# Interleaving of the last two output-projection tiles with the start of the convolutional FFN: the step constant for one tile's features and the priority of the feature reloads

A Trainium2 kernel in Tile, reviewed for correctness before it was run.

## The reference

~~~python
import jax, jax.numpy as jnp
from jax import lax
import numpy as np
D_MODEL = 1024
BATCH = 1
SEQ = 128
DEPTH = 1
DEC_BATCH = 1
DEC_SEQ = 1024
PAST_LEN = 128
GRID_W = 64
MIX_WIDTH = D_MODEL
LRU_WIDTH = MIX_WIDTH // 2
LRU_BLOCKS = 8
LRU_BLOCK_W = LRU_WIDTH // LRU_BLOCKS
LRU_CONV_WIDTH = 4
LRU_CONV_PAD_LEFT = 2
LRU_C = 8.0
RET_WIDTH = MIX_WIDTH - LRU_WIDTH
RET_HEADS = 4
RET_HEAD_DIM = RET_WIDTH // RET_HEADS
RET_CHUNK = 128
IN_WIDTH = 2 * LRU_WIDTH + 4 * RET_WIDTH
FFN_HIDDEN = ((8 * D_MODEL // 3 + 127) // 128) * 128
FFN_CONV_WIDTH = 3
N_MOD = 6
EPS = 1e-6
kernel_name = 'hymba_rglru_retention_convffn_dit_step'
def _rmsnorm(x, w):
    x32 = x.astype(jnp.float32)
    y = x32 * lax.rsqrt(jnp.mean(x32 * x32, axis=-1, keepdims=True) + EPS)
    return (y * w.astype(jnp.float32)).astype(x.dtype)
def _group_norm_heads(o):
    mu = jnp.mean(o, axis=-1, keepdims=True)
    var = jnp.mean(jnp.square(o - mu), axis=-1, keepdims=True)
    return (o - mu) * lax.rsqrt(var + EPS)
def _modulation(cvec, w, b):
    return (jax.nn.silu(cvec) @ w + b)[:, None, :]
def _dwconv1d(x, w, b, pad_left):
    width = w.shape[0]
    t = x.shape[1]
    xp = jnp.pad(x, ((0, 0), (pad_left, width - 1 - pad_left), (0, 0)))
    return sum(xp[:, j:j + t] * w[j] for j in range(width)) + b
def _dwconv2d_grid(x, w, b):
    bsz, t, ch = x.shape
    rows = t // GRID_W
    g = x.reshape(bsz, rows, GRID_W, ch)
    y = lax.conv_general_dilated(g, w[:, :, None, :], (1, 1), 'SAME',
                                 dimension_numbers=('NHWC', 'HWIO', 'NHWC'),
                                 feature_group_count=ch)
    return y.reshape(bsz, t, ch) + b
def _linear_combine(e1, e2):
    a1, b1 = e1
    a2, b2 = e2
    return a1 * a2, a2 * b1 + b2
def _rglru_dir(x, w_a, b_a, w_x, b_x, lam, h0, reverse):
    bsz, t, wdt = x.shape
    xb = x.reshape(bsz, t, LRU_BLOCKS, LRU_BLOCK_W)
    r = jax.nn.sigmoid(jnp.einsum('btnc,ncd->btnd', xb, w_a).reshape(bsz, t, wdt) + b_a)
    i = jax.nn.sigmoid(jnp.einsum('btnc,ncd->btnd', xb, w_x).reshape(bsz, t, wdt) + b_x)
    log_a = -LRU_C * r * jax.nn.softplus(-lam.astype(jnp.float32))
    a = jnp.exp(log_a)
    u = jnp.sqrt(-jnp.expm1(2.0 * log_a)) * (i * x)
    edge = -1 if reverse else 0
    u = u.at[:, edge].add(a[:, edge] * h0)
    _, h = lax.associative_scan(_linear_combine, (a, u), axis=1, reverse=reverse)
    return h, h[:, edge]
def _retention_dir(q, k, v, log_gamma, s0):
    bsz, t, nh, dh = q.shape
    n = t // RET_CHUNK
    q = q.reshape(bsz, n, RET_CHUNK, nh, dh)
    k = k.reshape(bsz, n, RET_CHUNK, nh, dh)
    v = v.reshape(bsz, n, RET_CHUNK, nh, dh)
    pos = jnp.arange(RET_CHUNK, dtype=jnp.float32)
    rel = pos[:, None] - pos[None, :]
    lg = log_gamma[:, None, None]
    intra_decay = jnp.where(rel >= 0, jnp.exp(lg * jnp.maximum(rel, 0.0)), 0.0)
    scores = jnp.einsum('bnihd,bnjhd->bnhij', q, k) * intra_decay
    intra = jnp.einsum('bnhij,bnjhe->bnihe', scores, v)
    tail = jnp.exp(log_gamma[:, None] * (RET_CHUNK - 1 - pos))
    head = jnp.exp(log_gamma[:, None] * (pos + 1.0))
    chunk_kv = jnp.einsum('bnjhd,bnjhe,hj->nbhde', k, v, tail)
    g_chunk = jnp.exp(log_gamma * RET_CHUNK)[:, None, None]
    def step(s, kv):
        return g_chunk * s + kv, s
    s_final, s_before = lax.scan(step, s0, chunk_kv)
    cross = jnp.einsum('bnihd,nbhde,hi->bnihe', q, s_before, head)
    return (intra + cross).reshape(bsz, t, nh, dh), s_final
def _retention_bidir(q, k, v, lg_fw, lg_bw, s_fw, s_bw):
    o_fw, sf = _retention_dir(q, k, v, lg_fw, s_fw)
    o_bw, sb = _retention_dir(q[:, ::-1], k[:, ::-1], v[:, ::-1], lg_bw, s_bw)
    return o_fw + o_bw[:, ::-1], sf, sb
def _layer(x, mod, p, st, latent):
    bsz, t, _ = x.shape
    shift1, scale1, gate1, shift2, scale2, gate2 = jnp.split(mod, N_MOD, axis=-1)
    h = _rmsnorm(x, p['norm1_w']) * (1.0 + scale1) + shift1
    proj = h @ p['w_in']
    L, R = LRU_WIDTH, RET_WIDTH
    lru_x, lru_g, q, k, v, ret_g = jnp.split(
        proj, [L, 2 * L, 2 * L + R, 2 * L + 2 * R, 2 * L + 3 * R], axis=-1)
    xc = _dwconv1d(lru_x, p['lru_conv_w'], p['lru_conv_b'], LRU_CONV_PAD_LEFT).astype(jnp.float32)
    h_fw, s_lru_fw = _rglru_dir(xc, p['lru_wa_fw'], p['lru_ba_fw'], p['lru_wx_fw'], p['lru_bx_fw'],
                                p['lru_lambda_fw'], st[0], False)
    h_bw, s_lru_bw = _rglru_dir(xc, p['lru_wa_bw'], p['lru_ba_bw'], p['lru_wx_bw'], p['lru_bx_bw'],
                                p['lru_lambda_bw'], st[1], True)
    y_lru = (h_fw + h_bw).astype(x.dtype) * jax.nn.gelu(lru_g)
    qh = q.reshape(bsz, t, RET_HEADS, RET_HEAD_DIM).astype(jnp.float32)
    kh = k.reshape(bsz, t, RET_HEADS, RET_HEAD_DIM).astype(jnp.float32) * (RET_HEAD_DIM ** -0.5)
    vh = v.reshape(bsz, t, RET_HEADS, RET_HEAD_DIM).astype(jnp.float32)
    lg_fw = jax.nn.log_sigmoid(p['ret_decay_fw'].astype(jnp.float32))
    lg_bw = jax.nn.log_sigmoid(p['ret_decay_bw'].astype(jnp.float32))
    o, s_ret_fw, s_ret_bw = _retention_bidir(qh, kh, vh, lg_fw, lg_bw, st[2], st[3])
    o = _group_norm_heads(o).reshape(bsz, t, RET_WIDTH) * p['ret_gn_w'].astype(jnp.float32)
    y_ret = o.astype(x.dtype) * jax.nn.silu(ret_g)
    x = x + gate1 * (jnp.concatenate([y_lru, y_ret], axis=-1) @ p['w_out'])
    h = _rmsnorm(x, p['norm2_w']) * (1.0 + scale2) + shift2
    g = h @ p['ffn_w_gate']
    if latent:
        g = _dwconv2d_grid(g, p['ffn_conv_w'], p['ffn_conv_b'])
    else:
        g = _dwconv1d(g, p['ffn_conv_w'][1], p['ffn_conv_b'], 1)
    x = x + gate2 * ((jax.nn.gelu(g) * (h @ p['ffn_w_up'])) @ p['ffn_w_down'])
    finals = (s_lru_fw.astype(x.dtype), s_lru_bw.astype(x.dtype),
              s_ret_fw.astype(x.dtype), s_ret_bw.astype(x.dtype))
    return x, finals
def setup_inputs(seed: int = 0) -> dict:
    key = jax.random.key(seed)
    ks = iter(jax.random.split(key, 48))
    def nrm(shape, scale):
        return scale * jax.random.normal(next(ks), shape, jnp.float32)
    def lru_lambda():
        a = jax.random.uniform(next(ks), (DEPTH, LRU_WIDTH), jnp.float32, 0.9, 0.999)
        pr = a ** (1.0 / LRU_C)
        return jnp.log(pr) - jnp.log1p(-pr)
    ret_base = jnp.log(2.0 ** (5.0 + jnp.arange(RET_HEADS, dtype=jnp.float32)) - 1.0)
    return {
        'x_prompt': nrm((BATCH, SEQ, D_MODEL), 1.0),
        'x_sample': nrm((DEC_BATCH, DEC_SEQ, D_MODEL), 1.0),
        'state_lru_fw': nrm((DEC_BATCH, DEPTH, LRU_WIDTH), 0.5),
        'state_lru_bw': nrm((DEC_BATCH, DEPTH, LRU_WIDTH), 0.5),
        'state_ret_fw': nrm((DEC_BATCH, DEPTH, RET_HEADS, RET_HEAD_DIM, RET_HEAD_DIM), 0.3),
        'state_ret_bw': nrm((DEC_BATCH, DEPTH, RET_HEADS, RET_HEAD_DIM, RET_HEAD_DIM), 0.3),
        'c': nrm((DEC_BATCH, D_MODEL), 1.0),
        'c_ctx': nrm((D_MODEL,), 1.0),
        'norm1_w': 1.0 + nrm((DEPTH, D_MODEL), 0.02),
        'w_mod': nrm((DEPTH, D_MODEL, N_MOD * D_MODEL), 0.5 * D_MODEL ** -0.5),
        'b_mod': nrm((DEPTH, N_MOD * D_MODEL), 0.02),
        'w_in': nrm((DEPTH, D_MODEL, IN_WIDTH), D_MODEL ** -0.5),
        'lru_conv_w': nrm((DEPTH, LRU_CONV_WIDTH, LRU_WIDTH), LRU_CONV_WIDTH ** -0.5),
        'lru_conv_b': nrm((DEPTH, LRU_WIDTH), 0.02),
        'lru_wa_fw': nrm((DEPTH, LRU_BLOCKS, LRU_BLOCK_W, LRU_BLOCK_W), LRU_BLOCK_W ** -0.5),
        'lru_ba_fw': nrm((DEPTH, LRU_WIDTH), 0.02),
        'lru_wx_fw': nrm((DEPTH, LRU_BLOCKS, LRU_BLOCK_W, LRU_BLOCK_W), LRU_BLOCK_W ** -0.5),
        'lru_bx_fw': nrm((DEPTH, LRU_WIDTH), 0.02),
        'lru_lambda_fw': lru_lambda(),
        'lru_wa_bw': nrm((DEPTH, LRU_BLOCKS, LRU_BLOCK_W, LRU_BLOCK_W), LRU_BLOCK_W ** -0.5),
        'lru_ba_bw': nrm((DEPTH, LRU_WIDTH), 0.02),
        'lru_wx_bw': nrm((DEPTH, LRU_BLOCKS, LRU_BLOCK_W, LRU_BLOCK_W), LRU_BLOCK_W ** -0.5),
        'lru_bx_bw': nrm((DEPTH, LRU_WIDTH), 0.02),
        'lru_lambda_bw': lru_lambda(),
        'ret_decay_fw': ret_base[None, :] + nrm((DEPTH, RET_HEADS), 0.1),
        'ret_decay_bw': ret_base[None, :] + nrm((DEPTH, RET_HEADS), 0.1),
        'ret_gn_w': 1.0 + nrm((DEPTH, RET_WIDTH), 0.02),
        'w_out': nrm((DEPTH, MIX_WIDTH, D_MODEL), MIX_WIDTH ** -0.5),
        'norm2_w': 1.0 + nrm((DEPTH, D_MODEL), 0.02),
        'ffn_w_gate': nrm((DEPTH, D_MODEL, FFN_HIDDEN), D_MODEL ** -0.5),
        'ffn_w_up': nrm((DEPTH, D_MODEL, FFN_HIDDEN), D_MODEL ** -0.5),
        'ffn_conv_w': nrm((DEPTH, FFN_CONV_WIDTH, FFN_CONV_WIDTH, FFN_HIDDEN), 1.0 / FFN_CONV_WIDTH),
        'ffn_conv_b': nrm((DEPTH, FFN_HIDDEN), 0.02),
        'ffn_w_down': nrm((DEPTH, FFN_HIDDEN, D_MODEL), FFN_HIDDEN ** -0.5),
        'final_norm_w': 1.0 + nrm((D_MODEL,), 0.02),
    }
def reference(x_prompt, x_sample, state_lru_fw, state_lru_bw, state_ret_fw, state_ret_bw, c, c_ctx,
              norm1_w, w_mod, b_mod, w_in, lru_conv_w, lru_conv_b,
              lru_wa_fw, lru_ba_fw, lru_wx_fw, lru_bx_fw, lru_lambda_fw,
              lru_wa_bw, lru_ba_bw, lru_wx_bw, lru_bx_bw, lru_lambda_bw,
              ret_decay_fw, ret_decay_bw, ret_gn_w, w_out, norm2_w,
              ffn_w_gate, ffn_w_up, ffn_conv_w, ffn_conv_b, ffn_w_down, final_norm_w):
    x_p = x_prompt
    x_s = x_sample
    bp = x_prompt.shape[0]
    lru_fw_list, lru_bw_list, ret_fw_list, ret_bw_list = [], [], [], []
    for l in range(DEPTH):
        p = dict(norm1_w=norm1_w[l], w_in=w_in[l], lru_conv_w=lru_conv_w[l], lru_conv_b=lru_conv_b[l],
                 lru_wa_fw=lru_wa_fw[l], lru_ba_fw=lru_ba_fw[l], lru_wx_fw=lru_wx_fw[l],
                 lru_bx_fw=lru_bx_fw[l], lru_lambda_fw=lru_lambda_fw[l],
                 lru_wa_bw=lru_wa_bw[l], lru_ba_bw=lru_ba_bw[l], lru_wx_bw=lru_wx_bw[l],
                 lru_bx_bw=lru_bx_bw[l], lru_lambda_bw=lru_lambda_bw[l],
                 ret_decay_fw=ret_decay_fw[l], ret_decay_bw=ret_decay_bw[l], ret_gn_w=ret_gn_w[l],
                 w_out=w_out[l], norm2_w=norm2_w[l], ffn_w_gate=ffn_w_gate[l], ffn_w_up=ffn_w_up[l],
                 ffn_conv_w=ffn_conv_w[l], ffn_conv_b=ffn_conv_b[l], ffn_w_down=ffn_w_down[l])
        mod_ctx = _modulation(c_ctx[None, :], w_mod[l], b_mod[l])
        mod_lat = _modulation(c, w_mod[l], b_mod[l])
        init_ctx = (jnp.zeros((bp, LRU_WIDTH), jnp.float32),
                    jnp.zeros((bp, LRU_WIDTH), jnp.float32),
                    jnp.zeros((bp, RET_HEADS, RET_HEAD_DIM, RET_HEAD_DIM), jnp.float32),
                    jnp.zeros((bp, RET_HEADS, RET_HEAD_DIM, RET_HEAD_DIM), jnp.float32))
        x_p, finals = _layer(x_p, mod_ctx, p, init_ctx, False)
        lru_fw_list.append(finals[0])
        lru_bw_list.append(finals[1])
        ret_fw_list.append(finals[2])
        ret_bw_list.append(finals[3])
        init_lat = (state_lru_fw[:, l].astype(jnp.float32), state_lru_bw[:, l].astype(jnp.float32),
                    state_ret_fw[:, l].astype(jnp.float32), state_ret_bw[:, l].astype(jnp.float32))
        x_s, _ = _layer(x_s, mod_lat, p, init_lat, True)
    y_prompt = _rmsnorm(x_p, final_norm_w)
    y_sample = _rmsnorm(x_s, final_norm_w)
    new_lru_fw = jnp.stack(lru_fw_list, axis=1)
    new_lru_bw = jnp.stack(lru_bw_list, axis=1)
    new_ret_fw = jnp.stack(ret_fw_list, axis=1)
    new_ret_bw = jnp.stack(ret_bw_list, axis=1)
    return (y_prompt, y_sample, new_lru_fw, new_lru_bw, new_ret_fw, new_ret_bw)
_drawn_inputs = setup_inputs
def setup_inputs(seed=0):
    import zlib
    import numpy as np
    out = dict(_drawn_inputs(seed))
    spreads = {}
    factors = {'state_lru_fw': 3.687,
     'state_lru_bw': 4.741,
     'state_ret_fw': 8.0,
     'state_ret_bw': 8.0,
     'lru_ba_fw': 8.0,
     'lru_bx_fw': 7.458,
     'lru_ba_bw': 8.0,
     'lru_bx_bw': 8.0,
     'ret_gn_w': 22.82,
     'norm2_w': 8.0,
     'ffn_conv_b': 8.0,
     'final_norm_w': 8.025}
    for name, (base, spread) in spreads.items():
        noise = np.random.default_rng([zlib.crc32(name.encode()), seed]).standard_normal(out[name].shape)
        drawn = base * np.exp(spread * noise) if base else spread * noise
        out[name] = __import__('jax').numpy.asarray(drawn.astype(out[name].dtype))
    for name, factor in factors.items():
        out[name] = (out[name] * factor).astype(out[name].dtype)
    return out
~~~

## The kernel before

This version produced NaN or inf:

~~~text
NonfiniteError: hsc_75 has 131072 nan elements, 100%
~~~

Parts that the change does not touch are left out, as marked.

~~~python
import numpy as np
import concourse.bass as bass
import concourse.tile as tile
from concourse import mybir
F32 = mybir.dt.float32
F32R = mybir.dt.float32r
BF16 = mybir.dt.bfloat16
AF = mybir.ActivationFunctionType
ALU = mybir.AluOpType
MUL, ADD, SUB = ALU.mult, ALU.add, ALU.subtract
D = 1024
T = 1152
NB = 3
BW = 384
NT = 9
KD = 8
LW = 512
FH = 2816
NF = 22
EPS = 1e-6
U = T
HW = U + 16
EV, A0, AD, ND1, ND2, FK = 150, 3, 7, 4, 4, 6
P_N1, P_N2, P_CW, P_CB, P_GB, P_LAM, P_H0, P_GN = 0, 8, 16, 32, 36, 52, 385, 68
P_BM, P_FW, P_FB, P_NE, P_DL, P_C, P_BG = 72, 104, 302, 324, 352, 353, 369
NP = 393
SEQ = ('c1 m0 p0 x0 h0 m1 x1 h1 m2 x2 w1 c0 m3 x3 m4 x4 w2 m5 x5 l0 m6 x6 w3 p1 m7 x7 | '
       'y0 s0 t1 y1 s1 t2 l1 y2 s2 t3 y3 s3 t4 y4 s4 t5 y5 s5 t6 y6 s6 t7 y7 s7 t8 t0')
WARM, NU, CD = 4, 14, 1
PIN0 = True
PIN1 = False
PINH = True
PINS = False
G0 = 0
ND = (0, 6)
CPIN = ()
M0 = 9
FB = (6, 0, 1)
EXTRA = ((4, 'l', 0), (20, 'g', 0))
PA, PB = (), ()
PINL = True
PRE = (10, 300, 100)
PM = [(m, k) for m in (1, 2, 3) for k in range(0, 8, 2)]
TORD = (1, 2, 3, 0, 4, 5, 6, 7, 8)
ORDER = ("R0 L0 R0 L0 R0 L0 R0 R0 R1 L1 L0 R1 R0 L1 L1 R1 R1 R1 R1 L2 "
         "R2 L1 R2 L2 R2 R3 L2 R2 R2 R2 R3 L3 R3 R3 L3 R3 L3 R3 L2 L3")
FIRST = (0, 12, 16, 8)
class Rot:
    def __init__(self, views):
        self.v, self.i = views, -1
    def __call__(self):
        self.i += 1
        return self.v[self.i % len(self.v)]
def body(tc, I, O):
    nc = tc.nc
    V, S, G, PE, Q = nc.vector, nc.scalar, nc.gpsimd, nc.tensor, nc.sync
    from contextlib import ExitStack
    ctx = ExitStack()
    with ctx:
        cp_ = ctx.enter_context(tc.tile_pool(name="cst", bufs=1))
        wp = ctx.enter_context(tc.tile_pool(name="wp", bufs=1))
        hp = ctx.enter_context(tc.tile_pool(name="hp", bufs=16))
        pp = ctx.enter_context(tc.tile_pool(name="pp", bufs=1, space=bass.MemoryType.PSUM))
        dp = ctx.enter_context(tc.tile_pool(name="dp", bufs=1, space=bass.MemoryType.DRAM))
        ps = pp.tile([128, 8, 512], F32, name="ps")
        ysc = dp.tile([NT, KD, 128, 128], F32, name="ysc")
        x2sc = dp.tile([NT, 128, D], F32, name="x2sc")
        rvec = dp.tile([2, 4, 128], F32, name="rvec")
        tvec = dp.tile([4, 256], F32, name="tvec")
        mrow = dp.tile([2, 2, D], F32, name="mrow")
        hsc = dp.tile([6, 128, D], F32, name="hsc")
        asc = dp.tile([NF, 128, T], F32, name="asc")
        def new(n):
            uid[0] += 1
            return cp_.tile([128, n], F32, name="c%d" % uid[0])
        uid = [0]
        ident, par = new(128), new(NP)
        Ac2, Bc2 = new(16), new(16)
        stat, mh = new(32), new(8)
        nlru, b1c, gcol = new(8), new(16), new(16)
        def wr():
            return wp.tile([128, 1024], F32, name="wr", tag="wr", bufs=4)
        def wh():
            return wp.tile([128, 1024], F32R, name="wh", tag="wh", bufs=3)
        def wl():
            return wp.tile([128, 1024], F32R, name="wl", tag="wl", bufs=3)
        def wg():
            return wp.tile([128, 1024], F32, name="wg", tag="g", bufs=2)
        def wt():
            return wp.tile([128, 1024], F32, name="wt", tag="wt", bufs=2)
        def ht_(n=U, dt=F32R, name="h", h0=0):
            return hp.tile([128, HW], dt, name=name, tag="h")[:, h0:h0 + n]
        pj = tc.tile_pool(name="pj", bufs=1)
        pq = pj.__enter__()
        def u_(name, n=U, dt=F32):
            return pq.tile([128, n], dt, name=name, tag="u", bufs=NU)
        def t_(name, n, bufs):
            return pq.tile([128, n], F32, name=name, tag=name, bufs=bufs)
        Ac1, Bc1, rcol, ecol, negsp, halfsp, mc = (
            t_(n, w, 1) for n, w in (("Ac1", 16), ("Bc1", 16), ("rcol", 28), ("ecol", 28), ("negsp", 8), ("halfsp", 8), ("mc", 64)))
        def pc(o, n=1):
            return par[:, o:o + n]
        hh = [ht_(U + 2, name="hh", h0=HW - U - 2) for _ in range(KD)]
        hl = [ht_(U + 2, name="hl", h0=HW - U - 2) for _ in range(KD)]
        def b3(v):
            return v.rearrange("p (b n) -> p b n", b=NB)
        def psg(b0):
            return ps[:, b0:b0 + NB, 0:BW]
        gb = Rot([0, 3])
        sbk = Rot([6, 7])
        def mm(out, l, r, start, stop):
            PE.matmul(out, l, r, start=start, stop=stop, skip_group_check=True)
        after, last_load = None, [None]
        def prep(src, n=1024, new=None):
            with tc.high_priority(offset=PREP):
                raw, h, l = (a()[:, :n] for a in new or (wr, wh, wl))
                with tc.issue_after(after) if after else ExitStack():
                    last_load[0] = Q.dma_start(raw, src)
                S.activation(h, raw, AF.Copy)
                G.tensor_tensor(l, raw, h.bitcast(F32), SUB)
            return h, l
        def cols(b, shift):
            return slice(b * BW, (b + 1) * BW) if not shift else slice(0 if b == 0 else 2 + b * BW, 2 + (b + 1) * BW)
        def gemm_T(b0, w, xh, xl, shift=False):
            h, l = (a.rearrange("p (k m) -> p k m", m=128) for a in w)
            nk = len(xh)
            for k in range(nk):
                for i, (a, x) in enumerate(((h, xh), (h, xl), (l, xh))):
                    for b in range(NB):
                        o = slice(2 if shift and b else 0, BW + 2 if shift else BW)
                        mm(ps[:, b0 + b, o], a[:, k, :], x[k][:, cols(b, shift)],
                           k == 0 and i == 0, k == nk - 1 and i == 2)
        def mj():
            return pq.tile([128, D], BF16, name="mj")
        def order():
            return tc.issue_after(after) if after else ExitStack()
        def crow_load(c):
            with order():
                ld = Q.dma_start(crow[c], I["crow"][:, c * D:(c + 1) * D].to_broadcast([128, D]))
            S.activation(crow[c], crow[c], AF.Silu)
            return ld
        xs, xb, msc, msh = {}, {}, {}, {}
        def x_load(k):
            xs[k] = u_("xs")[:, BW:]
            with order():
                return Q.dma_start(xs[k], I["xt"][k, :, BW:])
        def y_load(k):
            xb[k] = t_(*YT[k])
            with order():
                return Q.dma_start(xb[k], I["xt"][k, :, :BW])
        def mod_load(k):
            msc[k] = wg() if k % 2 else wr()
            with order():
                return Q.dma_start(msc[k], I["wm"][0, k])
        def shift_load(k):
            msh[k] = wr()
            with order():
                return Q.dma_start(msh[k], I["wms"][k])
        def tok_load(t):
            raw = wg()
            with order():
                ld = Q.dma_start(raw, I["x"][t * 128:(t + 1) * 128])
            S.activation(raw, raw, AF.Square, accum_out=stat[:, t:t + 1])
            return ld
        def par_load(i):
            with order():
                return Q.dma_start(ident, I["ident"]) if i else Q.dma_start(par, I["par"])
        YT = [(n, BW, c) for n, c in (("kb", 2), ("qf", 1), ("qb", 1), ("am", 1), ("kb", 2), ("qf", 1), ("qb", 1), ("am", 1))]
        crow = [wt() for c in range(2)]
        ones = t_("so", 128, 1)
        V.memset(ones, 1.0)
        zero = t_("msk", BW, 1)
        V.memset(zero, 0.0)
        for _ in range(WARM):
            mm(ps[:, 0, :BW], zero[:, 0:128], zero, True, True)
        S.activation(mh, zero[:, 0:8], AF.Silu)
        V.memset(ecol, float(np.e))
        V.memset(mh, -0.5)
        PREP = 0
        wf, wf0, wx = [], [], []
        def wf_load(p, v=slice(0, D)):
            if v.start == 0:
                wf0.append(u_("wraw")[:, :D])
            with order():
                return Q.dma_start(wf0[p][:, v], I["wfirst"][p, :, v])
        def half_load(i):
            return wf_load(0, slice(i * 512, (i + 1) * 512))
        def wf_prep(k):
            p, v = k // 2, slice(k % 2 * 512, (k % 2 + 1) * 512)
            if k % 2 == 0:
                wf.append((wh(), wl()) if p < 3 else (u_("wf", D, F32R), u_("wf", D, F32R)))
            h, l = (a[:, v] for a in wf[p])
            S.activation(h, wf0[p][:, v], AF.Copy)
            tc.keep_in_program_order(V.tensor_tensor(l, wf0[p][:, v], h.bitcast(F32), SUB))
        def wl_load(i):
            raw = wr()
            wx.append(raw)
            with order():
                return Q.dma_start(raw, I["win"][EXTRA[i][0]])
        def wx_prep(i):
            h, l = u_("wf", D, F32R), u_("wf", D, F32R)
            wf.append((h, l))
            S.activation(h, wx[i], AF.Copy)
            tc.keep_in_program_order(V.tensor_tensor(l, wx[i], h.bitcast(F32), SUB))
        def loads(seq):
            nonlocal after
            for a in seq.split():
                ld = {"w": wf_load, "m": mod_load, "s": shift_load, "x": x_load, "y": y_load, "c": crow_load,
# ... lines 209 to 252 left out
        SS = u_("ss")
# ... lines 254 to 334 left out
        FK = tuple(zip(FIRST, "xkvq", (0,) * 4)) + EXTRA
# ... lines 336 to 356 left out
        def complete(j):
            i, kind, c = FK[j]
            b = B0[j]
            dst = early[i]
# ... lines 361 to 397 left out
        def mod_bg(m, k, dst, rows, junk, raw, pin=False):
            with tc.issue_after(after) if after and m < 4 else ExitStack():
                Q.dma_start(raw, I["wm"][m, k])
            mod_dot(dst, k, raw, rows, junk, pin, pool=(0,) if (m, k) in PM else ())
# ... lines 402 to 410 left out
        def mod_step():
            if not todo:
                return
            m, k = todo.pop(0)
            with tc.high_priority(offset=PREP):
                mod_bg(m, k, (Bc2, Ac2, gcol)[m - 1], crow, mj(), wg(), True)
            if m == 1:
# ... lines 418 to 473 left out
        def ret(h):
            RK, = mtile(12 + h, "k", h)
            yield
            RV, = mtile(16 + h, "v", h)
            yield
            RVN, RSB, RSF = (u_(n) for n in ("rvn", "rsb", "rsf"))
            msk = t_("msk", BW, 1)
            tv = tvec[h:h + 1, :]
            Q.dma_start(msk[:, 0:128], bass.AP(tensor=tv.tensor, offset=tv.offset, ap=[[1, 128], [1, 128]]))
            for i in range(2):
                Q.dma_start(msk[:, 128 * (i + 1):128 * (i + 2)], rvec[i, h:h + 1].to_broadcast([128, 128]))
# ... lines 485 to 488 left out
            SB, SF = (v[:, 0:1024].rearrange("p (c e) -> p c e", e=128) for v in (RSB, RSF))
# ... lines 490 to 529 left out
            RQ, = mtile(8 + h, "q", h)
            yield
            RG, = mtile(20 + h, "g", h)
# ... lines 533 to 575 left out
        for i, g in enumerate(ORDER.split()):
            PREP = PRE[1] if i >= PRE[0] else PRE[2]
# ... lines 578 to 585 left out
        fpc = tc.tile_pool(name="fp", bufs=1)
        fp = fpc.__enter__()
        xb0 = [fp.tile([128, KD, BW], F32R, name="xb%d" % i) for i in range(2)]
        xq = {q: [fp.tile([128, 4, BW], F32R, name="x%s%d" % (q, i)) for i in range(2)] for q in ("11", "21", "22")}
        woh = [ht_(D, name="woh") for _ in range(KD)]
        wol = [ht_(D, name="wol") for _ in range(KD)]
        Y = {}
# ... lines 593 to 625 left out
        class Post:
# ... lines 627 to 643 left out
            def features(self):
                t, c, tm = self.t, self.c, self.tm
                ht = fp.tile([128, KD, 128], F32, name="ht", tag="ht")
# ... lines 647 to 688 left out
        WO = (3, 6, 4, 7, 5, 8)
# ... lines 690 to 697 left out
        gr, ga = [], [fp.tile([128, U], F32, name="ga")]
        pu, p1_ = fp.tile([128, 4 * BW], F32, name="pu"), Rot([0, 3])
        bw = lambda v, j: v[:, j * BW:(j + 1) * BW]
        X = {q: [[v[:, k] for k in range(4)] for v in xq[q]] for q in xq}
# ... lines 702 to 707 left out
        def sw():
            return (wp.tile([128, 1024], F32R, name="sh", tag="g", bufs=2),
                    wp.tile([128, 1024], F32R, name="sl", tag="wt", bufs=2))
        class Mat:
# ... lines 712 to 715 left out
            def load(self, r=None):
                self.raw.append(wr() if r is None else r)
                Q.dma_start(self.raw[-1], I["wffn"][2 * self.p + len(self.raw) - 1, self.m])
            @property
            def d(self):
                return gr[2 * self.m:2 * self.m + 2]
            def split(self, name, raw):
                if name[0] == "n":
                    h, l = wh(), wl()
                else:
                    h, l = sw()
                for (o, i) in raw:
                    s_.activation(h[:, o], i, AF.Copy)
                for (o, i) in raw:
                    g_.tensor_tensor(l[:, o], i, h[:, o].bitcast(F32), SUB)
                f = [v3(v) for v in (h, l)]
                a, b = ([v[:, 4 * j:4 * j + 4] for v in f] for j in range(2))
                self.w.update({"n1": dict(n1=f, a11=a, a12=b), "n2": dict(n2=f, a22=b), "s12": dict(s1=a, s2=b),
                               "s43": dict(s4=a, s3=b)}[name])
            def n1(self):
                self.split("n1", [(slice(0, 1024), self.raw[0])])
            def n2(self):
                self.split("n2", [(slice(0, 1024), self.raw[1])])
            def sums(self, j):
                a11, a12, a21, a22 = (r[:, i * 512:(i + 1) * 512] for r in self.raw for i in range(2))
                if j == 0:
                    self.s = fp.tile([128, D], F32, name="s12", tag="ht")
                s1, s2 = self.s[:, :512], self.s[:, 512:]
                for o, x, y, op in (((s1, a21, a22, ADD), (s2, s1, a11, SUB)), ((a11, a11, a21, SUB), (a12, a12, s2, SUB)))[j]:
                    g_.tensor_tensor(o, x, y, op)
            def sums_in_place(self):
                a11, a12, a21, a22 = (r[:, i * 512:(i + 1) * 512] for r in self.raw for i in range(2))
                for o, x, y, op in ((a22, a21, a22, ADD), (a21, a11, a21, SUB), (a11, a22, a11, SUB), (a12, a12, a11, SUB)):
                    g_.tensor_tensor(o, x, y, op)
                self.s = None
            def s12(self):
                a, b = self.raw
                self.split("s12", [(slice(0, 1024), self.s)] if self.s is not None else
                           [(slice(0, 512), b[:, 512:]), (slice(512, 1024), a[:, :512])])
            def s43(self):
                a, b = self.raw
                self.split("s43", [(slice(0, 512), a[:, 512:]),
                                   (slice(512, 1024), a[:, :512] if self.s is not None else b[:, :512])])
            def prod(self, o, w, x, first):
                w = self.w[w]
                nk = len(x[0])
                for k in range(nk):
                    for i, (a, b) in enumerate(((0, 0), (0, 1), (1, 0))):
                        pe_.matmul(o, w[a][:, k, :], x[b][k], start=first and k == 0 and i == 0,
                                   stop=k == nk - 1 and i == 2, skip_group_check=True)
            def b0(self, j):
                o = reg()
                self.prod(o, "n%d" % (j + 1), X0, True)
                s_.activation(bw(self.d[j], 0), o, AF.Copy)
            def p1(self):
                self.A = reg()
                self.prod(self.A, "a11", X["11"], True)
                self.f = tmp(p1_())
                s_.activation(self.f, self.A, AF.Copy)
            def p2(self):
                self.prod(self.A, "a12", X["21"], False)
                s_.activation(bw(self.d[0], 1), self.A, AF.Copy)
            def p6(self):
                self.B = reg()
                self.prod(self.B, "s2", X["t2"], True)
                self.u = tmp(1)
                v_.tensor_tensor(self.u, self.f, self.B, ADD)
            def p5(self):
                self.C = reg()
                self.prod(self.C, "s1", X["t1"], True)
            def r5(self):
                self.v = tmp(2)
                v_.tensor_tensor(self.v, self.f, self.C, ADD)
            def p7(self):
                self.prod(self.B, "s3", X["t3"], False)
                v_.tensor_tensor(bw(self.d[1], 2), self.v, self.B, ADD)
            def p3(self):
                self.prod(self.C, "s4", X["22"], False)
                v_.tensor_tensor(bw(self.d[0], 2), self.u, self.C, ADD)
            def p4(self):
                self.prod(self.B, "a22", X["t4"], False)
                v_.tensor_tensor(bw(self.d[1], 1), self.f, self.B, ADD)
        def tmp(i):
            return bw(pu, i)
        class Conv:
            def __init__(self, n):
                self.n, self.g, self.u, self.o = n, gr[n % 2], gr[2 + n % 2], ga[n % 2]
                self.j = iter([(j, c) for j in range(9) if j != 4 for c in range(1 + (j // 3 == 1))])
            def center(self):
                n = self.n
                s_.activation(cvp, self.g, AF.Identity, bias=pc(P_FB + n), scale=pc(P_FW + 9 * n + 4))
            def taps(self, n):
                gs, cs, g = rs3(self.g), rs3(cvp), self.g
                for j, c in [next(self.j) for _ in range(n)]:
                    dr, dc = j // 3 - 1, j % 3 - 1
                    wt_ = pc(P_FW + 9 * self.n + j)
                    if c:
                        o = cvp[:, max(0, -dc):128 - max(0, dc)]
                        v_.scalar_tensor_tensor(o, g[:, max(0, dc):128 - max(0, -dc)], wt_, o, MUL, ADD)
                        continue
                    rl, rh, cl, ch = max(0, -dr), 16 - max(0, dr), max(0, -dc), 64 - max(0, dc)
                    o = cs[:, rl:rh, cl:ch]
                    v_.scalar_tensor_tensor(o, gs[:, rl + dr:rh + dr, cl + dc:ch + dc], wt_, o, MUL, ADD)
            def gelu(self):
                s_.activation(self.o, cvp, AF.Gelu_apprx_tanh)
            def gated(self):
                v_.tensor_tensor(self.o, self.o, self.u, MUL)
                Q.dma_start(asc[self.n], self.o)
        dw = []
        def w_down(e=g_):
            raw = wr()
            h, l = (wh(), wl()) if len(dw) % 5 < 3 else sw()
            Q.dma_start(raw, I["wdown"][len(dw) % NF])
            s_.activation(h, raw, AF.Copy)
            e.tensor_tensor(l, raw, h.bitcast(F32), SUB)
            dw.append((h, l))
        def a_prep(i):
            a = at()
            raw, h, l = (bw(a, j) for j in range(3))
            Q.dma_start(raw.bitcast(F32), asc[i % NF][:, i // NF * BW:(i // NF + 1) * BW])
            s_.activation(h, raw.bitcast(F32), AF.Copy)
            v_.tensor_tensor(l, raw.bitcast(F32), h.bitcast(F32), SUB)
            ah.append((h, l))
        ah = []
        class Down:
            n1 = n2 = staticmethod(w_down)
            def s43(self):
                for i in range(A0):
                    a_prep(i)
                w_down()
            def __getattr__(self, a):
                return lambda *x: None
        def matrix(M, nx, cA, cB, m):
            if m:
                cA.center()
            else:
                cA.gated()
                cB.taps(5)
            nx.n1()
            nx.sums(0)
            M.b0(0)
            if m:
                cA.taps(5)
            M.p1()
            if not m:
                cB.gelu()
            M.p6()
            if m:
                cA.taps(5)
            else:
                cB.gated()
            M.p5()
            M.r5()
            nx.s12()
            if m:
                cA.gelu()
            M.p2()
            if m:
                cB.center()
            nx.n2()
            nx.sums(1)
            M.p7()
            if m:
                cB.taps(4)
            M.b0(1)
            M.p3()
            if m:
                cB.taps(1)
            nx.s43()
            M.p4()
        p_ = [pr(), pr()]
        y_load(8, 0)
        y_load(5, 1)
        y_load(8, 1)
        P5 = Post(5, p_[0], v_, s_, g_, pe_)
        Ma = Mat(0, 0)
        Ma.n1()
        for k in range(KD):
            y_mm(5, k, p_[0])
        P5.gate()
        Ma.n2()
        P5.norm()
        Mb = Mat(0, 1, [wr()])
        P8 = Post(8, p_[1], v_, s_, g_, pe_)
        for k in range(KD):
            if k == FK:
                P5.halves(P5.features())
            y_mm(8, k, p_[1])
        gr += [ht_(dt=F32, name="gr") for _ in range(3)]
        t123 = [[ht_(name="t") for _ in range(2)] for _ in range(4)]
        t4 = [ht_(name="t") for _ in range(3)]
        gr.insert(0, ht_(dt=F32, name="gr"))
        ga.append(ht_(dt=F32, name="ga"))
        def xt(T, hl):
            return [bw(t123[k][hl], T - 1) if T < 4 else bw(t4[hl], k) if k < 3 else bw(t4[2], hl) for k in range(4)]
        X.update({"t%d" % T: [xt(T, hl) for hl in range(2)] for T in range(1, 5)})
        def t_sum(i, a, b):
            a, b = (v.rearrange("p (k i) -> p k i", i=128) for v in (a, b))
            tt = [v[:, BW:].rearrange("p (k q i) -> p k q i", q=3, i=128) for v in gr[2:4]]
            r4 = gr[1][:, BW:BW + 512].rearrange("p (k i) -> p k i", i=128)
            for j, t in enumerate(tt):
                f, g = slice(2 * j, 2 * j + 2), slice(4 + 2 * j, 6 + 2 * j)
                v_.tensor_tensor(t[:, :, 0], b[:, f], a[:, f], SUB)
                v_.tensor_tensor(t[:, :, 1], b[:, g], t[:, :, 0], SUB)
                v_.tensor_tensor(t[:, :, 2], b[:, g], b[:, f], SUB)
                v_.tensor_tensor(r4[:, f], a[:, g], t[:, :, 1], SUB)
            sl = slice(i * 128, (i + 1) * 128)
            n_ = lambda v: v.rearrange("p (q n) -> p q n", n=BW)[:, :, sl]
            return ([(tt[k // 2][:, k % 2], *(n_(v) for v in t123[k])) for k in range(4)],
                    [(r4[:, :3], *(n_(v[:, :3 * BW]) for v in t4[:2])),
                     (r4[:, 3:], *(n_(v[:, :BW]) for v in (t4[2], t4[2][:, BW:])))])
        def t_split(sums, part, *todo):
            for src, h, l in sums[part]:
                if "h" in todo:
                    s_.activation(h, src, AF.Copy)
                if "l" in todo:
                    v_.tensor_tensor(l, src, h.bitcast(F32), SUB)
        def h_load(t, v):
            with tc.high_priority(offset=0):
                Q.dma_start(v, hsc[t - 3])
            return v
        both = (0, 1)
        t0 = t_sum(0, h_load(3, ga[0][:, :D]), h_load(6, pu[:, BW:BW + D]))
        Mb.load(ga[0][:, :D])
        h4, h5, h7 = h_load(4, wg()), h_load(5, ga[1][:, :D]), h_load(7, pu[:, BW:BW + D])
        P8.gate()
        t_split(t0, 0, "h", "l")
        P8.norm()
        Ma.sums_in_place()
        t_split(t0, 1, "h", "l")
        Ma.b0(0)
        Ma.b0(1)
        t1 = t_sum(1, h4, h7)
        Ma.p1()
        ht8 = P8.features()
        Mb.n1()
        Ma.s12()
        for p in both:
            t_split(t1, p, "h", "l")
        Ma.p2()
        Mb.b0(0)
        Mb.n2()
        t2 = t_sum(2, h5, ht8.rearrange("p k i -> p (k i)"))
        t_split(t2, 0, "h", "l")
        Mb.b0(1)
        Mb.b0 = lambda j: None
        t_split(t2, 1, "h", "l")
        P8.halves(ht8)
        Ma.s43()
        Ma.p6()
        Ma.p5()
        Ma.r5()
        Ma.p7()
        Mb.sums(0)
        Mb.s12()
        Mb.sums(1)
        Ma.p3()
        Mb.s43()
        Ma.p4()
        at = Rot([v for k in t123 for v in k] + t4)
        for p in range(NF // 2):
            cA, cB = Conv(2 * p), Conv(2 * p + 1)
            Ma = Mat(p + 1, 0) if p + 1 < NF // 2 else Down()
            matrix(Mb, Ma, cA, cB, 1)
            if p + 1 < NF // 2:
                Mb = Mat(p + 1, 1)
                matrix(Ma, Mb, cA, cB, 0)
        fpc.__exit__(None, None, None)
        p2 = ctx.enter_context(tc.tile_pool(name="p2", bufs=1))
        n_ = lambda name, bufs=1, dt=F32: p2.tile([128, D], dt, name=name, tag=name, bufs=bufs)
        hv = lambda v: v.rearrange("p (h n) -> p h n", n=512)
        crow = g2 = fnw = None
        def out_tile(t, pair):
            halves = 2 if t == NT - 1 else 1
            ss, rs = stat[:, t:t + 1], stat[:, 16 + t:17 + t]
            part = stat[:, 30:32]
            xv = n_("xv", 3)
            Q.dma_start(xv, x2sc[t])
            dst = O["yp"] if t == 0 else O["ys"][(t - 1) * 128:t * 128]
            tm, sq = n_("tm", 3), n_("sq")
            w = D // halves
            for h in range(halves):
                sl = slice(h * w, (h + 1) * w)
                with tc.high_priority(offset=EV):
                    V.tensor_tensor(hv(tm[:, sl]), ps[:, pair + h * (halves - 1):pair + h + 3 - halves, :],
                                    hv(g2[0 if t == 0 else 1][:, sl]), MUL)
                    V.tensor_tensor(tm[:, sl], tm[:, sl], xv[:, sl], ADD)
                S.activation(sq[:, sl], tm[:, sl], AF.Square, scale=1.0 / 32,
                             accum_out=ss if halves == 1 else part[:, h:h + 1])
            if halves > 1:
                V.scalar_tensor_tensor(ss, part[:, 0:1], EPS, part[:, 1:2], ADD, ADD)
            else:
                V.tensor_scalar(ss, ss, EPS, None, ADD)
            G.tensor_tensor(rs, ss, mh[:, 0:1], ALU.pow)
            for h in range(halves):
                sl = slice(h * w, (h + 1) * w)
                V.scalar_tensor_tensor(tm[:, sl], tm[:, sl], rs, fnw[:, sl], MUL, MUL)
                Q.dma_start(dst[:, sl], tm[:, sl])
        mw = []
        cB.taps(3)
        for i in range(A0, AD):
            a_prep(i)
        cB.taps(2)
        w_down()
        cA.gated()
        pairs = ((6, 4, 0), (2, 6, 4), (0, 2, 6))
        def d_mm(g, n, i, hs=(0, 1)):
            h, l = (v[:, i * 128:(i + 1) * 128] for v in ah[g * NF + n])
            nat(pairs[g][i], h, l, *dw[g * NF + n], n == 0, n == NF - 1, hs)
        for g in range(3):
            for n in range(NF):
                j = g * NF + n
                if j + AD < 3 * NF:
                    a_prep(j + AD)
                if not 0 < j < ND1 and len(dw) < 3 * NF:
                    w_down(v_)
                for i in range(2 if j < ND1 else 0 if j >= 3 * NF - ND2 else 3):
                    d_mm(g, n, i)
                if j == 3 * NF - 1:
                    for i, hs in ((0, (0, 1)), (1, (0, 1)), (2, (0,)), (2, (1,))):
                        for m in range(NF - ND2, NF):
                            d_mm(g, m, i, hs)
                        if hs[-1]:
                            out_tile(3 * g + i, pairs[g][i])
                if j == ND1 - 1:
                    cB.gelu()
                    cB.gated()
                    for m in range(ND1):
                        d_mm(g, m, 2)
                        if m < ND1 - 1:
                            w_down(v_)
                if j == ND1:
                    crow = [n_("crow", 2) for c in range(2)]
                    for c in range(2):
                        crow_load(c)
                if 4 <= j < 12:
                    mw.append(n_("mw", 3))
                    Q.dma_start(mw[-1], I["wm"][4, j - 4])
                if 6 <= j < 14:
                    mod_dot(gcol, j - 6, mw[j - 6], crow, n_("mj2", 1, BF16), True)
                if j == 16:
                    mod_gate(1, n_("sq"))
                    g2 = [n_("g2", 2), n_("g2", 2)]
                    for c in range(2):
                        Q.dma_start(g2[c], mrow[1, c:c + 1].to_broadcast([128, D]))
                    fnw = n_("fnw")
                    Q.dma_start(fnw, I["fnw"].to_broadcast([128, D]))
            for i in range(3 if g < 2 else 0):
                out_tile(3 * g + i, pairs[g][i])
_OUTS = {"yp": (128, D), "ys": (1024, D), "nlru": (128, 8), "nret_fw": (4, 128, 128), "nret_bw": (4, 128, 128)}
def _pack(inputs):
    f = {k: np.asarray(v, dtype=np.asarray(v).dtype) for k, v in inputs.items()}
    col = lambda a, n: np.asarray(a).reshape(n, 128).T
    d = {}
    d["x"] = np.concatenate([f["x_prompt"][0], f["x_sample"][0]], 0)
    d["xt"] = d["x"].T.reshape(8, 128, T)
    par = np.zeros((128, NP), np.float32)
    def put(o, a):
        par[:, o:o + a.shape[1]] = a
    put(P_N1, col(f["norm1_w"][0], 8))
    put(P_N2, col(f["norm2_w"][0], 8))
    put(P_CW, col(f["lru_conv_w"][0], 16))
    put(P_CB, col(f["lru_conv_b"][0], 4))
    for i, n in enumerate(("lru_ba_fw", "lru_bx_fw", "lru_ba_bw", "lru_bx_bw")):
        put(P_GB + 4 * i, col(f[n][0], 4))
    for i, s in enumerate(("fw", "bw")):
        put(P_LAM + 4 * i, col(f["lru_lambda_" + s][0], 4))
        put(P_H0 + 4 * i, col(f["state_lru_" + s][0, 0], 4))
    put(P_LAM + 8, np.repeat(np.concatenate([f["ret_decay_fw"], f["ret_decay_bw"]], 1), 128, axis=0))
    put(P_GN, col(f["ret_gn_w"][0], 4))
    bm = f["b_mod"][0].reshape(6, D)
    for i, m in enumerate((1, 0, 3, 4)):
        put(P_BM + 8 * i, col(bm[m], 8))
    put(P_FW, f["ffn_conv_w"][0].reshape(9, NF, 128).transpose(2, 1, 0).reshape(128, 9 * NF))
    put(P_FB, col(f["ffn_conv_b"][0], NF))
    p = np.arange(128, dtype=np.float32)
    ne = np.stack([p + 1, 127 - p, 0 * p + 128, p + 1, 128 - p, p, 0 * p + 128], 1)
    put(P_NE, np.repeat(ne, 4, axis=1))
    par[127, P_DL] = 1.0
    for i, m in enumerate((2, 5)):
        put(P_BG + 8 * i, col(bm[m], 8))
    put(P_C, np.stack([col(f["c_ctx"], 8), col(f["c"][0], 8)], 2).reshape(128, 16))
    d["par"] = par
    d["ident"] = np.eye(128, dtype=np.float32)
    wm = f["w_mod"][0].reshape(D, 6, 8, 128).transpose(1, 2, 3, 0)
    d["wm"] = wm[[1, 3, 4, 2, 5]]
    d["wms"] = wm[0]
    d["crow"] = np.concatenate([f["c_ctx"], f["c"][0]]).reshape(1, 2 * D)
    d["win"] = f["w_in"][0].reshape(8, 128, 24, 128).transpose(2, 1, 0, 3).reshape(24, 128, 1024)
    d["wfirst"] = d["win"][list(FIRST)].reshape(4, 128, 4, 2, 128).transpose(2, 1, 3, 0, 4).reshape(4, 128, 1024)
    wg = np.zeros((4, 128, 4, 128), np.float32)
    for i, n in enumerate(("lru_wa_fw", "lru_wx_fw", "lru_wa_bw", "lru_wx_bw")):
        for b in range(8):
            s = 64 * (b % 2)
            wg[b // 2, s:s + 64, i, s:s + 64] = f[n][0, b]
    d["wgate"] = wg.reshape(4, 128, 512)
    d["sret"] = np.stack([f["state_ret_fw"][0, 0], f["state_ret_bw"][0, 0]])
    d["wout"] = f["w_out"][0].reshape(2, 4, 128, D).transpose(1, 0, 2, 3).reshape(8, 128, D)
    g, u = (f[n][0].reshape(8, 128, NF, 128).transpose(2, 1, 0, 3).reshape(NF, 128, 1024)
            for n in ("ffn_w_gate", "ffn_w_up"))
    d["wffn"] = np.stack([g, u], 1)
    d["wdown"] = f["ffn_w_down"][0].reshape(NF, 128, D)
    d["fnw"] = f["final_norm_w"].reshape(1, D)
    return {k: np.ascontiguousarray(v) for k, v in d.items()}
def kernel(**inputs):
# ... lines 1121 to 1124 left out
    I = {n: nc.dram_tensor("in_" + n, a.shape, mybir.dt.from_np(a.dtype), kind="ExternalInput").ap()
         for n, a in arrays.items()}
    O = {n: nc.dram_tensor("out_" + n, s, F32, kind="ExternalOutput").ap() for n, s in _OUTS.items()}
    with tile.TileContext(nc, schedule_with_timeline_sim=True) as tc:
        body(tc, I, O)
    r = run_bass_kernel_spmd(nc, [{"in_" + n: a for n, a in arrays.items()}], core_ids=[0]).results[0]
# ... lines 1131 to 1135 left out
~~~

## The change

The change gives the step at which tile 5's normalised features are produced its own constant, `KP`. With it, `P5.halves(P5.features())` runs inside tile 8's projection loop, two steps before that loop ends. It also raises the scheduling priority of the `hsc` reloads to 600, so the feature tiles needed for the Winograd operand sums T1 to T4 are fetched early. The sums should then be able to start as soon as buffers come free.

~~~diff
--- before.py
+++ after.py
@@ -19,9 +19,9 @@
 NF = 22
 EPS = 1e-6
 U = T
 HW = U + 16
-EV, A0, AD, ND1, ND2, FK = 150, 3, 7, 4, 4, 6
+EV, A0, AD, ND1, ND2, KP = 150, 3, 7, 4, 4, 6
 P_N1, P_N2, P_CW, P_CB, P_GB, P_LAM, P_H0, P_GN = 0, 8, 16, 32, 36, 52, 385, 68
 P_BM, P_FW, P_FB, P_NE, P_DL, P_C, P_BG = 72, 104, 302, 324, 352, 353, 369
 NP = 393
 SEQ = ('c1 m0 p0 x0 h0 m1 x1 h1 m2 x2 w1 c0 m3 x3 m4 x4 w2 m5 x5 l0 m6 x6 w3 p1 m7 x7 | '
@@ -897,9 +897,9 @@
         P5.norm()
         Mb = Mat(0, 1, [wr()])
         P8 = Post(8, p_[1], v_, s_, g_, pe_)
         for k in range(KD):
-            if k == FK:
+            if k == KP:
                 P5.halves(P5.features())
             y_mm(8, k, p_[1])
         gr += [ht_(dt=F32, name="gr") for _ in range(3)]
         t123 = [[ht_(name="t") for _ in range(2)] for _ in range(4)]
@@ -930,9 +930,9 @@
                     s_.activation(h, src, AF.Copy)
                 if "l" in todo:
                     v_.tensor_tensor(l, src, h.bitcast(F32), SUB)
         def h_load(t, v):
-            with tc.high_priority(offset=0):
+            with tc.high_priority(offset=600):
                 Q.dma_start(v, hsc[t - 3])
             return v
         both = (0, 1)
         t0 = t_sum(0, h_load(3, ga[0][:, :D]), h_load(6, pu[:, BW:BW + D]))
~~~

## The check

The check is the build for the chip, then a run in the instruction-level simulator with its race detector on. The run must end, and the outputs must be finite and agree with the reference within bounds. The ways it can end:

A. it passes
B. a data race: two accesses to the same memory (SBUF, PSUM or DRAM) that nothing orders, a PSUM bank conflict among them
C. a semaphore race: a wait that different increments can meet, or an increment or clear that is not ordered with a wait and can change what the wait sees
D. deadlock or hang: instructions wait on each other for ever, whether the build finds the cycle, the simulator stops, or the run times out
E. NaN or inf turns up in an output or on the way
F. wrong values: finite, but they differ from the reference by more than the check allows
G. a read of memory that was never written or still holds another tile's data, or an access out of bounds
H. the build refuses the kernel: no space, an operand or instruction that the hardware rules do not allow, or a check of the builder such as low-precision accumulation
I. the chip stops the program with an error

## The review, before the run

**What failed before.** `body` assigns `FK = tuple(zip(FIRST, ...)) + EXTRA`, so `FK` is local to `body` and hides the module's 6. `k == FK` compared an integer with a tuple and was never true, so `P5.halves(P5.features())` never ran. `h_load(5, ...)` then read a never-written `hsc[2]`. That is 128 × 1024 = 131072 elements, the reported count at 100%. The columns of `xq["11"]` and `xq["21"]` for tile 5 would have been unwritten too.

**The rename.** No visible code in `body` binds `KP`, so it resolves to 6. `range(KD)` reaches 6, so the call happens exactly once. A second `k == FK` in the hidden lines around `WO` would keep the NaN. The diff removes the module's `FK` and renames one use, so this is unlikely.

**Tag `ht`, one buffer.** P5's `ht` is written and read at k = 6. P8's `ht8` is next, and its last visible use is `P8.halves(ht8)`. `Mb.sums(0)` takes the slot only after that. `Ma` uses `sums_in_place`, so it needs no slot. Safe.

**Pool `hp`, 16 buffers.** `woh` and `wol` fill it, and the last of them are held until `y_mm(8, 7)`. The new tiles are 3 + 8 + 3 + 1 + 1 = 16, all first written later. The extra call sits before them and should allocate no `h`, since the same methods serve other tiles while the pool is full. Safe.

**Tags `wh`/`wl`, three buffers.** The order is Ma.n1, Ma.n2, Mb.n1, Mb.n2. The fourth needs Ma.n1 released, and `Ma.p2()` precedes `Mb.n2()`. Safe.

**Tags `g`/`wt`, two buffers.** `h4` is done after `t_sum(1)`, before `Ma.s12`. `Mb.s12` follows `Ma.p6` and `Ma.p5`. `Mb.s43` follows `Ma.p7` and `Ma.p3`. Safe.

**Priority 600.** This changes the order among ready work only. Reloads still depend on the writes of `hsc`. `h7` into `pu` still waits for `t_sum(0)` to read `h6`, and `Mb.load(ga[0])` waits likewise. First writes per tag keep code order, so `ga[1]` cannot overtake the `gr` tiles that `t_sum(0)` writes. Every constraint agrees with code order, so the offset alone should not create a cycle.

**P5's lifetime.** `self.tm` now lives to k = 6, across `Mb = Mat(0, 1, [wr()])` and the construction of P8. P5's features do not depend on a load for P8. The hidden constructor of `Post` is why some doubt remains.

**PSUM.** P5's features run while tile 8's group is open in `p_[1]`. A starting matmul in that bank would clear its accumulate bits (the Trainium skill, "PSUM — Partial Sum Buffer"). `p_[0]` is free after `P5.gate()`. `P8.features()` likewise runs while `Ma.p1`'s group is open, so the method appears to use separate banks. The bank choice is hidden.

**Arithmetic.** T1 = b12 − b11, T2 = b22 − T1, T3 = b22 − b12, T4 = b21 − T2. The in-place weight sums give S1 in a22, S3 in a21, S2 in a11 and S4 in a12, matching the splits. The outputs are P1+P2, P1+P6+P5+P3, P1+P6+P7+P4 and P1+P5+P6+P7, which is right with T4's sign.

**Scratch.** `tt` uses columns 384 to 1151 of `gr[2:4]`, and `r4` uses 384 to 895 of `gr[1]`. The early `b0` results go to columns 0 to 383. `Ma.p7` writes `gr[1]` from 768, after the last split. Safe.

**Tail.** `cA.gated()` touches `ga[0]` after `fpc.__exit__`. The first `p2` tile is written at j = 4, and a release covers all accessors of a tile. Probably ordered, and the change leaves it alone.

**Least trust:** the hidden `features`/`halves` at k = 6, for their PSUM bank and slot lifetimes.

A 0.77, B 0.04, C 0.01, D 0.05, E 0.04, F 0.04, G 0.02, H 0.02, I 0.01

Forecast: A

## The result

The version passed the check. It also gave the right result on a Trainium2 chip.

## Why

**The earlier failure and its repair.** `FK = tuple(zip(FIRST, "xkvq", (0,) * 4)) + EXTRA` assigns inside `body`, so every `FK` in `body` is that tuple and not the module's 6. `k == FK` was false on all eight trips. `P5.halves(P5.features())` was skipped, yet `h_load(5, ga[1][:, :D])` still read `hsc[2]`. One slice of `hsc` is 128 × 1024 = 131072 elements, the size the tool reported as all NaN. The error does not print the slice's index. Index 2 follows from `hsc[t - 3]` and the skipped call.

`KP` is bound at module level, and no printed line of `body` rebinds it. Over k = 0 to 7 the test `k == KP` holds once, at k = 6. That call precedes the reload in code order, so the read of `hsc[2]` has a write to depend on.

**The reloads at priority 600.** `Q.dma_start(v, hsc[t - 3])` may be picked earlier among ready work, but its dependencies stay.
- It still waits for the store of its slice.
- `h7` goes to `pu[:, BW:BW + D]`, the bytes of `h6`, and waits until `t_sum(0, ...)` has read them. `Mb.load(ga[0][:, :D])` waits in the same way for the readers of `h3`.
- `ga[1]` is one of 16 new tiles of tag `h`. First writes within a tag follow code order, so `ga[1]` comes after the `gr` tiles written by the first `t_sum`. Their data come from tiles 3 and 6. The visible code makes no `h` tile for P5 to wait on, so these edges point forward in code order.

**Slots.**
- The single `ht` buffer passes from P5's tile to `ht8`, then to `Mb.sums(0)`, which stands after `P8.halves(ht8)`. This first `Ma` takes none, because `sums_in_place` works inside its raw tiles and sets `self.s = None`. Had `Mb.sums(0)` stood before `P8.halves(ht8)`, its first write would have waited for a release behind it in code.
- `wh` and `wl` have three slots. Counting from `Ma.n1()` in the printed code, `Mb.n2()` is the fourth user and stands after `Ma.p2()`, the last reader of `Ma`'s `n1` weights.

**Numbers.**
- The sums T1 to T4 and the in-place S1 to S4 agree with the visible output sums. T4 has the opposite sign from the usual form, and `p4` adds it.
- `tt` uses columns 384 to 1151 of `gr[2:4]`, and `r4` uses 384 to 895 of `gr[1]`. The early `b0` results occupy only columns 0 to 383. `Ma.p7` overwrites part of `r4` only after the last `t_split`.

**Small slips that would break it.** A `KP` of 8 or more would skip the call again and bring back the read of an unwritten slice. Moving the call after `h_load(5, ...)` would put the read before the write in code order.

**What the evidence does not settle.** No run of the rename without the priority change is printed, nor of the reverse. The earlier version never reached a tile-5 feature call at k = 6, so its run says nothing about that call. The banks used by `features` and `halves` while tile 8 accumulates are in lines left out. The pass shows that the arrangement works without showing which line secures it. Whether priority 600 shortens the run is not shown.

## On a chip

The Trainium skill, "PSUM — Partial Sum Buffer", says PSUM data and accumulate bits persist from one kernel to the next within a runtime process, and that a group lacking its clearing first matmul adds onto whatever is there where the bits are set and overwrites where they are clear. In the printed code `mm` passes `start` and `prod` sets it on the first product of a fresh region, and this version was also right on a Trainium2 chip; the regions chosen by `reg()` are in lines left out.

## The review in hindsight

The forecast was right. The deciding step was the first paragraph: `FK` is local to `body` and "`k == FK` compared an integer with a tuple and was never true". Matching 131072 to one `hsc` slice made the printed error fit that line, and counting `range(KD)` against `KP` showed that the call now happens once.

The second useful step was to treat the new priority as a reordering of ready work and check the overwritten destinations (`pu`, `ga[0]`) for earlier readers and `ga[1]` for its slot order. The buffer of `h4` was checked for its release only.

One step is weaker than it looks. In the PSUM paragraph the review reasons that `P8.features()` runs while `Ma.p1`'s group is open, "so the method appears to use separate banks". That takes the design's correctness as evidence for its banks. The review does say that the bank choice is hidden and puts its least trust there.

## What to carry to other kernels

When a module constant and a function's variable share a name, an assignment anywhere in the function, without a `global` declaration, hides the constant throughout it, and an `==` between an integer and a tuple is false without any error. When such a guard is repaired, check at least two things: that the guarded call now happens the expected number of times, and that the newly reached code fits the slots, buffers and PSUM banks around it, since the failing run never exercised it. Match the element count in a NaN report to the shape of one slice as a hint that a producer was skipped, then find which one from the code. For a changed scheduling priority, list each destination's earlier readers and its slot order, because those dependencies still bind.
